# A change to a kernel

A Trainium2 kernel in raw Bass. Each change is traced through the code before it is run; then its result is given, and at the end why.

## The inputs

From the reference program:

~~~python
D_MODEL = 1024
BATCH = 1
SEQ = 256
DEPTH = 2
ATTN_HEAD_DIM = 64
ATTN_HEADS = D_MODEL // (2 * ATTN_HEAD_DIM)
ATTN_WIDTH = ATTN_HEADS * 2 * ATTN_HEAD_DIM
Q_BLOCK = 128
NUM_BUCKETS = 32
MAX_EXACT = NUM_BUCKETS // 2
MAX_DISTANCE = 128
SSD_D_INNER = 2 * D_MODEL
SSD_HEAD_DIM = 64
SSD_HEADS = SSD_D_INNER // SSD_HEAD_DIM
SSD_GROUPS = 4
SSD_D_STATE = 128
SSD_CONV = 4
SSD_CHUNK = 128
SSD_CONV_DIM = SSD_D_INNER + 2 * SSD_GROUPS * SSD_D_STATE
SSD_IN_DIM = 2 * SSD_D_INNER + 2 * SSD_GROUPS * SSD_D_STATE + SSD_HEADS
FFN_DIM = D_MODEL * 7 // 2
N_EXPERTS = 8
TOP_K = 2
NORM_EPS = 1e-6
kernel_name = "hybrid_diffattn_ssd_moe"
_drawn_inputs = setup_inputs
def setup_inputs(seed: int = 0) -> dict:
    key = jax.random.key(seed)
    ks = iter(jax.random.split(key, 40))
    n_even = (DEPTH + 1) // 2
    n_odd = DEPTH // 2
    def nrm(shape, scale):
        return jax.random.normal(next(ks), shape, jnp.float32) * scale
    def gain(shape):
        return 1.0 + nrm(shape, 0.02)
    dt0 = jnp.exp(jax.random.uniform(next(ks), (n_odd, SSD_HEADS), jnp.float32)
                  * (math.log(0.1) - math.log(0.001)) + math.log(0.001))
    dt_bias = dt0 + jnp.log(-jnp.expm1(-dt0))
    a_log = jnp.log(jax.random.uniform(next(ks), (n_odd, SSD_HEADS), jnp.float32, minval=1.0, maxval=16.0))
    return {
        "x": nrm((BATCH, SEQ, D_MODEL), 1.0),
        "rel_bias": nrm((NUM_BUCKETS, ATTN_HEADS), 0.5),
        "norm_mix": gain((DEPTH, D_MODEL)),
        "norm_ffn": gain((DEPTH, D_MODEL)),
        "attn_w_in": nrm((n_even, D_MODEL, 3 * ATTN_WIDTH), D_MODEL ** -0.5),
        "attn_q_gain": gain((n_even, ATTN_HEAD_DIM)),
        "attn_k_gain": gain((n_even, ATTN_HEAD_DIM)),
        "attn_lambda": nrm((n_even, 4, ATTN_HEAD_DIM), 0.1),
        "attn_subln": gain((n_even, 2 * ATTN_HEAD_DIM)),
        "attn_w_out": nrm((n_even, ATTN_WIDTH, D_MODEL), ATTN_WIDTH ** -0.5),
        "ffn_w_gate": nrm((n_even, D_MODEL, FFN_DIM), D_MODEL ** -0.5),
        "ffn_w_up": nrm((n_even, D_MODEL, FFN_DIM), D_MODEL ** -0.5),
        "ffn_w_down": nrm((n_even, FFN_DIM, D_MODEL), FFN_DIM ** -0.5),
        "ssd_w_in": nrm((n_odd, D_MODEL, SSD_IN_DIM), D_MODEL ** -0.5),
        "ssd_conv_w": nrm((n_odd, SSD_CONV, SSD_CONV_DIM), SSD_CONV ** -0.5),
        "ssd_conv_b": nrm((n_odd, SSD_CONV_DIM), 0.02),
        "ssd_dt_bias": dt_bias,
        "ssd_a_log": a_log,
        "ssd_d": gain((n_odd, SSD_HEADS)),
        "ssd_norm": gain((n_odd, SSD_D_INNER)),
        "ssd_w_out": nrm((n_odd, SSD_D_INNER, D_MODEL), SSD_D_INNER ** -0.5),
        "moe_router": nrm((n_odd, D_MODEL, N_EXPERTS), D_MODEL ** -0.5),
        "moe_w_gate": nrm((n_odd, N_EXPERTS, D_MODEL, FFN_DIM), D_MODEL ** -0.5),
        "moe_w_up": nrm((n_odd, N_EXPERTS, D_MODEL, FFN_DIM), D_MODEL ** -0.5),
        "moe_w_down": nrm((n_odd, N_EXPERTS, FFN_DIM, D_MODEL), FFN_DIM ** -0.5),
    }
def setup_inputs(seed=0):
    import zlib
    import numpy as np
    out = dict(_drawn_inputs(seed))
    spreads = {}
    factors = {}
    for name, (base, spread) in spreads.items():
        noise = np.random.default_rng([zlib.crc32(name.encode()), seed]).standard_normal(out[name].shape)
        drawn = base * np.exp(spread * noise) if base else spread * noise
        out[name] = __import__('jax').numpy.asarray(drawn.astype(out[name].dtype))
    for name, factor in factors.items():
        out[name] = (out[name] * factor).astype(out[name].dtype)
    return out
~~~

## The kernel

This version passes the check below. Parts that the changes do not touch are left out, as marked.

~~~python
import math
from contextlib import ExitStack
import numpy as np
import concourse.bass as bass
from concourse import mybir
F32 = mybir.dt.float32
F32R = mybir.dt.float32r
I32 = mybir.dt.int32
ALU = mybir.AluOpType
ACT = mybir.ActivationFunctionType
AX_X = mybir.AxisListType.X
P = 128
D = 1024
KD = D // P
T = 256
# ... lines 16 to 46 left out
NORM_MIX, NORM_FFN, CONV_B, SSD_NORM, SUBLN, Q_GAIN, K_GAIN = 0, 16, 32, 56, 72, 73, 74
# ... lines 48 to 83 left out
def conv_block(i):
    return 16 + 2 * i if i < 4 else 2 * i - 8
class Chain:
    def __init__(self, eng, sem):
        self.eng, self.sem, self.n = eng, sem, 0
# ... lines 89 to 92 left out
class Banks:
# ... lines 94 to 97 left out
    def plan(self, name, bank, tile=None):
        self.at[name] = (bank, self.count[bank], self.fulls[bank], tile)
        self.count[bank] += 1
        self.fulls[bank] += tile is None
    def claim(self, pe, name):
        b, k = self.at[name][:2]
        if k:
            pe.wait_ge(self.free[b], k)
    def finish(self, ins, name):
        assert self.at[name][3] is None
        ins.then_inc(self.full[self.at[name][0]], 1)
# ... lines 109 to 114 left out
    def release(self, ins, name):
        ins.then_inc(self.free[self.at[name][0]], 1)
    def released(self, eng, name):
        b, k = self.at[name][:2]
        eng.wait_ge(self.free[b], k + 1)
# ... lines 120 to 155 left out
def hybrid_trunk(nc, x, rel_bias, norm_mix, norm_ffn, attn_w_in, attn_q_gain, attn_k_gain, attn_lambda,
# ... lines 157 to 166 left out
    with ExitStack() as ctx:
        def sb(name, shape, dt=F32):
            return ctx.enter_context(nc.sbuf_tensor(name, shape, dt))
        def sem(name):
            return ctx.enter_context(nc.semaphore(name))
        cst = sb("cst", [P, NCONST])
        colA = sb("colA", [P, 96])
        colB = sb("colB", [P, 80])
# ... lines 175 to 197 left out
        mem = sb("mem", [P, SLOT_AT + RING * SLOT])
# ... lines 199 to 222 left out
        (xsT, BT, CT, xd, cbm, mix, cvb, wdt, dtv, dta, da, acs, alog, rg) = carve(
            [(16, T), (4, T), (4, T), (2, 2 * 512), (2, T + P), (HPG, T + P), (2, 512), (KD, SH), (TT, SH), (TT, SH),
             (TT, 2 * SH), (TT, SH), (2, SH), (2, T)], *LAYER)
        zr = slot_mem(3).rearrange("p (b t) -> p b t", b=16)
        xr = slot_mem(3)[:, 2048:4096].rearrange("p (b n) -> p b n", b=4)
# ... lines 228 to 257 left out
        def C(name, n=P):
            a, b = CONSTS[name]
            return cst[0:n, a:b]
        bank = [ctx.enter_context(nc.psum_tensor(f"bank{b}", [P, 512], F32)) for b in range(8)]
# ... lines 262 to 267 left out
        B = Banks(full, free, dense_tile_end)
        DENSE_NORM = {("attn_out", 1): 1, ("ffn_down", NC_F - 1): 2}
        CONV_TILES = [("ssd_b", 0), ("ssd_c", 0)] + [("ssd_x", t) for t in range(4)]
        CORE_AT = {("ssd_x", 3): 0, ("ssd_z", 0): 1, ("ssd_z", 1): 2, ("ssd_z", 2): 3}
        B.plan("mix", 2)
        for i in range(4):
            B.plan(("x", i), 4 + i)
        B.plan("rowsB", 4), B.plan("rowsA", 5), B.plan("dcol", 6), B.plan("ubias", 7)
        B.plan(("ms", 0), 6)
        for at in range(28):
            if at in QK_MEAN_AT:
                for hf in range(2):
                    B.plan(("qk_ms", 2 * QK_MEAN_AT[at] + hf), QK_MEAN_BANK[QK_MEAN_AT[at]] + hf)
            if at in SCORES_AT:
                for m in range(2):
                    B.plan(("s", SCORES_AT[at], m), 4 + m)
            if at in TURN_AT:
                B.plan(("at", TURN_AT[at]), 6)
            if at in VALUES_AT:
                B.plan(("o", VALUES_AT[at]), VALUES_BANK[VALUES_AT[at]])
            if at in O_MEAN_AT:
                B.plan(("o_ms", O_MEAN_AT[at]), O_MEAN_BANK[O_MEAN_AT[at]])
            if at % 4 == 0 and at < 24:
                t = at // 4
                for hf in range(2):
                    if t < 4:
                        B.plan(("qk", 2 * t + hf), 2 * (t % 2) + hf, ("attn_k" if t % 2 else "attn_q", t // 2))
                    else:
                        B.plan(("v", 2 * t - 8 + hf), 2 * (t % 2) + hf, ("attn_v", t - 4))
        for b in range(4):
            B.plan(("attn_acc", b), b, ("attn_out", 1) if b == 3 else None)
        B.plan(("ms", 1), 0)
        for c in range(NC_F):
            for hf in range(2):
                B.plan(("g", c, hf), 4 + hf, ("ffn_gate", c)), B.plan(("u", c, hf), 6 + hf, ("ffn_up", c))
        for b in range(4):
            B.plan(("ffn_acc", b), b, ("ffn_down", NC_F - 1) if b == 3 else None)
        B.plan(("ms", 2), 0), B.plan("dt", 1), B.plan("acs", 2)
# ... lines 306 to 313 stand in the diff
                else:
                    B.plan(("conv", 10 + hf), CORE_BANKS[g][hf], CONV_TILES[5])
# ... lines 316 to 328 stand in the diff
            B.plan(("ssd_acc", b), b, ("ssd_out", 3) if b == 3 else None)
        XNAT_BANK = {0: 5, 2: 6, 1: 7, 3: 0}
        B.plan("logits", 4)
        for i, b in XNAT_BANK.items():
            B.plan(("xnat", i), b)
        B.plan("rank", 2), B.plan("list0", 7)
        dense_uses = list(B.count)
        J = Banks(full, free, None)
        for c in range(NC_F):
            J.plan(("g", c), c % 2), J.plan(("hidT", c), 6)
        J.plan(("gather", 0), 1), J.plan(("gather", 1), 3)
        J.plan("list", 7)
# ... lines 341 to 384 left out
        qk_sq, qk_rstd = sem("qk_sq"), sem("qk_rstd")
        lam_dot, lam_exp, lam_ready = sem("lam_dot"), sem("lam_exp"), sem("lam_ready")
        logit_ready, p_ready, attn_ready = sem("logit_ready"), sem("p_ready"), sem("attn_ready")
# ... lines 388 to 394 stand in the diff
        place_ready = sem("place_ready")
        list_ready, this_ready = sem("list_ready"), sem("this_ready")
        in_h_rows, in_hrow = sem("in_h_rows"), sem("in_hrow")
# ... lines 398 to 408 left out
        SOURCE = {
# ... lines 410 to 413 left out
            "ssd_z": lambda t: cols(W_IN, 512 * t), "ssd_x": lambda t: cols(W_IN, DI + 512 * t),
# ... lines 415 to 433 left out
        def _(sp):
# ... lines 435 to 440 left out
            for src, part, r0, c0 in (
                    (norm_ffn.rearrange("i (b p) -> (i b) p", p=P), 1, NORM_FFN, 0),
                    (ssd_conv_b[0].rearrange("(b p) -> b p", p=P), 1, CONV_B, 0),
# ... lines 444 to 461 left out
            def job_tiles(e, job, first):
                for m, (kind, c) in enumerate(ET):
# ... lines 464 to 466 left out
                    elif slot == 3:
                        B.ready(sp, ("y_ms", GROUPS - 1))
# ... lines 469 to 483 left out
        def _(pool):
            B.released(pool, "ubias")
# ... lines 486 to 489 left out
            B.released(pool, ("attn_acc", 3))
# ... lines 491 to 496 left out
            nc.gpsimd.tensor_tensor(wdt[:, :, :], wdt[:, :, :],
                                    colB[:, NORM_MIX + KD:NORM_MIX + 2 * KD].unsqueeze(2).broadcast_to([P, KD, SH]),
                                    ALU.mult).then_inc(wdt_ready, 1)
            pool.wait_ge(in_router, 16)
            nc.gpsimd.tensor_tensor(router[:, :, :], router[:, :, :],
                                    colB[:, NORM_FFN + KD:NORM_FFN + 2 * KD].unsqueeze(2).broadcast_to([P, KD, E]),
                                    ALU.mult).then_inc(router_ready, 1)
            for c in range(NC_F):
                for hf in range(2):
                    pool.wait_ge(gate_silu_done, 2 * c + hf + 1)
# ... lines 507 to 512 stand in the diff
            pool.wait_ge(token_rate, 1)
            pool.dma_start(gain_row, norm_ffn[1:2, :].broadcast_to([P, D])).then_inc(in_gain_row, 16)
            pool.wait_ge(rows_ready, 4)
# ... lines 516 to 518 left out
            def add_rows(job):
# ... lines 520 to 522 left out
                pool.indirect_dma_start(out[0], bass.IndirectOffsetOnAxis(this_token, 0), ynat[0:SLOTS, :], None,
                                        compute_op=ALU.add).then_inc(summed, 16)
# ... lines 525 to 548 left out
        def _(pe):
            def mm(o, lhsT, rhs, start, stop, shared=False):
                return nc.tensor.matmul(o, lhsT, rhs, start=start, stop=stop, skip_group_check=shared)
# ... lines 552 to 567 left out
            B.finish(nc.tensor.transpose(bank[2][:, 0:16], rows[0:16, 1, :], cst[0:16, 0:16]), "mix")
            pe.wait_ge(in_x, 16)
            for i in range(4):
                B.claim(pe, ("x", i))
                for j in range(2):
                    for tt in range(TT):
                        last = nc.tensor.transpose(bank[4 + i][:, j * T + tt * P:j * T + (tt + 1) * P],
                                                   xin[:, tt, (2 * i + j) * P:(2 * i + j + 1) * P], C("ident"))
                B.finish(last, ("x", i))
            def mean_of_sum(n):
                b = B.at["ms", n][0]
                B.claim(pe, ("ms", n))
                pe.wait_ge(in_const, 16)
                pe.wait_ge(sum_ready, n + 1)
                mm(bank[b][:, 0:T], C("mean_d"), sqT[:, 0, :], True, True)
                for tt in range(TT):
                    last = mm(bank[b][:, T + tt:T + tt + 1], sqT[:, 0, tt * P:(tt + 1) * P], C("mean_d")[:, 0:1],
                              True, True)
                B.finish(last, ("ms", n))
            def keep_busy(b, products, width=512, moving=cst):
                for _ in range(products):
                    mm(bank[b][:, 0:width], C("ident"), moving[:, 0:width], True, True)
# ... lines 590 to 604 left out
            def down(acc, tile, first, last_tile, between=None):
                if acc == "attn_acc":
                    act = in2[2 * tile[1]]
                else:
                    act, n = row_input(tile)
                    if tile == ("ffn_down", NC_F - 1):
                        B.claim(pe, ("conv", 0))
# ... lines 612 to 631 left out
            def attention(at):
# ... lines 633 to 646 left out
                if at in QK_MEAN_AT:
                    for hf in range(2):
                        i = 2 * QK_MEAN_AT[at] + hf
                        B.claim(pe, ("qk_ms", i))
                        pe.wait_ge(qk_sq, i + 1)
                        B.finish(mm(bank[B.at["qk_ms", i][0]][:, :], C("mean_hd"), sqb[:, hf, :], True, True), ("qk_ms", i))
                if at in SCORES_AT:
                    h = SCORES_AT[at]
                    pe.wait_ge(qk_done, 4 if h < 4 else 8)
                    for m in range(2):
                        B.claim(pe, ("s", h, m))
                        q, k = qT[HD * m:HD * (m + 1), h, :], kT[HD * m:HD * (m + 1), h, :]
                        mm(bank[4 + m][:, 0:P], q[:, 0:P], k[:, 0:P], True, True)
                        B.finish(mm(bank[4 + m][:, P:P + T], q[:, P:T], k[:, :], True, True), ("s", h, m))
                if at in TURN_AT:
                    h = TURN_AT[at]
                    B.claim(pe, ("at", h))
                    pe.wait_ge(attn_ready, h + 1)
                    for j in range(3):
                        last = nc.tensor.transpose(bank[6][:, j * P:(j + 1) * P], A[:, h % 2, j * P:(j + 1) * P],
                                                   C("anti"))
                    B.finish(last, ("at", h))
                if at in VALUES_AT:
                    b = VALUES_AT[at]
                    B.claim(pe, ("o", b))
                    for tt in range(TT):
                        B.released(pe, ("v", 2 * (b // 2) + tt))
                    for h in (2 * b, 2 * b + 1):
                        B.released(pe, ("at", h))
# ... lines 676 to 678 left out
                    B.finish(last, ("o", b))
                if at in O_MEAN_AT:
                    b = O_MEAN_AT[at]
                    B.claim(pe, ("o_ms", b))
                    pe.wait_ge(o_sq, b + 1)
                    B.finish(mm(bank[O_MEAN_BANK[b]][:, :], C("mean_v"), qT[:, 2 * b:2 * b + 2, :], True, True), ("o_ms", b))
            for t in range(6):
                tile = DT[t]
                for q in range(4):
                    attention(4 * t + q)
                    if q == 0:
                        for i in (2 * t, 2 * t + 1):
                            B.claim(pe, ("qk", i) if t < 4 else ("v", i - 8))
# ... lines 692 to 706 left out
            for tile in DT[DENSE[("ffn_gate", 0)]:DENSE[("ffn_down", NC_F - 1)] + 1]:
# ... lines 708 to 710 left out
                else:
                    b0 = 4 if kind == "ffn_gate" else 6
                    for hf in range(2):
                        B.claim(pe, (kind[4], c, hf))
# ... lines 715 to 718 left out
            def step_products():
                pe.wait_ge(wdt_ready, 1)
                B.claim(pe, "dt")
                for b in range(4):
                    B.released(pe, ("ffn_acc", b))
# ... lines 724 to 727 left out
                B.finish(last, "dt")
            def decay_products():
                B.claim(pe, "acs")
                pe.wait_ge(da_ready, 1)
                columns, by_head = bank[2][:, 0:TT * SH], bank[2][0:2 * SH, TT * SH:TT * SH + T]
                mm(columns[:, 0:SH], C("upto"), da[:, 0, 0:SH], True, True)
                mm(columns[:, SH:2 * SH], C("upto"), da[:, 1, 0:SH], True, False)
                mm(columns[:, SH:2 * SH], C("ones"), da[:, 0, 0:SH], False, True)
                upto_ones = cst[:, CONSTS["upto"][0]:CONSTS["ones"][1]]
                mm(by_head, da[:, 0, :], upto_ones, True, False)
                B.finish(mm(by_head[:, P:T], da[:, 1, :], C("upto"), False, True), "acs")
            def group_inputs(g):
                pe.wait_ge(conv_out, 4 + 2 * g + 2)
                for c in range(TT):
                    B.claim(pe, ("xn", g, c))
                    for b in range(4):
                        last = nc.tensor.transpose(bank[B.at["xn", g, c][0]][:, b * P:(b + 1) * P],
                                                   xsT[:, 4 * g + b, c * P:(c + 1) * P], C("ident"))
# ... lines 746 to 753 stand in the diff
                    B.claim(pe, ("ab", g, half, i))
                    for j in range(2):
                        h = g * HPG + 4 * half + 2 * i + j
                        last = mm(bank[7 - i][:, j * T:(j + 1) * T], pick[:, h:h + 1].broadcast_to([2 * SH, P]),
                                  acsT, True, True)
                    B.finish(last, ("ab", g, half, i))
            def group_output(g):
                for half in range(2):
                    B.claim(pe, ("y", g, half))
# ... lines 763 to 769 left out
                    B.finish(last, ("y", g, half))
            for t, tile in enumerate(CONV_TILES[:-1]):
                banks = (4 + (2 * t) % 4, 5 + (2 * t) % 4)
                for hf in range(2):
                    B.claim(pe, ("conv", 2 * t + hf))
                for q in range(4):
                    if t == 1 and q == 1:
                        mean_of_sum(2)
                    if t == 1 and q == 2:
                        step_products()
                    if t == 2 and q == 0:
# ... lines 781 to 806 stand in the diff
                        B.claim(pe, ("y_ms", g + 1))
                        pe.wait_ge(y_sum, g + 1)
                        B.finish(mm(bank[5 + g][:, 0:T], C("mean_g"), zr[:, 4 * g + 4, :], True, True), ("y_ms", g + 1))
# ... lines 810 to 813 left out
            B.claim(pe, "logits")
            for b in range(4):
                B.released(pe, ("ssd_acc", b))
# ... lines 817 to 821 left out
            B.finish(last, "logits")
            for i in XNAT_BANK:
                B.claim(pe, ("xnat", i))
                for k in range(4):
                    last = nc.tensor.transpose(bank[XNAT_BANK[i]][:, k * P:(k + 1) * P],
                                               xT[:, 4 * (i % 2) + k, (i // 2) * P:(i // 2 + 1) * P], C("ident"))
                B.finish(last, ("xnat", i))
            B.claim(pe, "rank")
            pe.wait_ge(sel_ready, 1)
            sel = oh[:, 2, :]
            mm(bank[2][:, 0:2 * E], C("before"), sel[:, 0:2 * E], True, False)
            mm(bank[2][:, E:2 * E], C("ones"), sel[:, 0:E], False, True)
            mm(bank[2][:, 2 * E:3 * E], C("ones"), sel[:, 0:E], True, False)
            B.finish(mm(bank[2][:, 2 * E:3 * E], C("ones"), sel[:, E:2 * E], False, True), "rank")
            keep_busy(3, 2, T)
            def gather_first():
                pe.wait_ge(place_ready, 1)
                for half in range(2):
                    b = 1 + 2 * half
                    for tt in range(TT):
                        B.released(pe, ("xnat", 2 * tt + half))
# ... lines 843 to 853 left out
            def first_list():
                pe.wait_ge(table_ready, 1)
                B.claim(pe, "list0")
                B.finish(slot_list(), "list0")
# ... lines 858 to 937 left out
        def _(act):
# ... lines 939 to 942 left out
            def logs_and_exps():
                nc.scalar.preload_act_table_set("natural_log_exp_and_others")
# ... lines 945 to 1032 left out
            def silu_gate(c):
                for hf in range(2):
                    B.released(act, ("g", c, hf))
                    fn(sg[:, 2 * (c % 2) + hf, :], sg[:, 2 * (c % 2) + hf, :], ACT.Silu).then_inc(gate_silu_done, 1)
# ... lines 1037 to 1042 left out
            def conv_first_tap(t, halves):
                for i in halves:
                    B.released(act, ("conv", i))
                    if i >= 2:
                        act.wait_ge(conv_out, i - 1)
                    for j in range(2):
                        blk = conv_block(i) + j
                        last = fn(cvb[:, i % 2, j * T:(j + 1) * T], xr[:, i % 4, j * T:(j + 1) * T], ACT.Identity,
                                  bias=colB[:, CONV_B + blk:CONV_B + blk + 1], scale=colA[:, 72 + blk:73 + blk])
                    last.then_inc(conv_first, 1)
            def conv_silu(k):
                act.wait_ge(taps_done, k + 1)
                dest = BT if k < 2 else CT if k < 4 else xsT
                at = 2 * k - (0 if k < 2 else 4 if k < 4 else 8)
                fn(dest[:, at:at + 2, :], cvb[:, k % 2, :], ACT.Silu).then_inc(conv_out, 1)
            def ssd_decays():
# ... lines 1059 to 1062 left out
                fn(dta[:, :, :], dta[:, :, :], ACT.Ln, bias=C("one")).then_inc(sp_ln, 1)
# ... lines 1064 to 1068 left out
            def core(g, half):
                B.released(act, "acs")
                if g:
                    B.ready(act, ("y", g - 1, 1))
                for i in range(2):
                    B.ready(act, ("ab", g, half, i))
# ... lines 1075 to 1080 left out
                    B.release(last, ("ab", g, half, i))
                for i in range(2):
                    B.released(act, ("ab", g, half, i))
                o = mix[:, 4 * half:4 * half + 4, :]
                fn(o, o, ACT.Exp, scale=-1.0).then_inc(dec_ready, 1)
            def gate_silu(groups):
                for g in groups:
                    for hf in range(2):
                        B.released(act, ("z", g, hf))
                    fn(zr[:, 4 * g:4 * g + 4, :], zr[:, 4 * g:4 * g + 4, :], ACT.Silu).then_inc(z_silu, 1)
            def gated_squares(groups):
                for g in groups:
                    act.wait_ge(gated, g + 1)
                    fn(zr[:, 4 * g:4 * g + 4, :], xsT[:, 4 * g:4 * g + 4, :], ACT.Square).then_inc(y_sq, 1)
            def y_rms(g):
                B.ready(act, ("y_ms", g))
                if g >= 2:
                    act.wait_ge(y_ready, g - 1)
                B.release(fn(rg[:, g % 2, :], bank[B.at["y_ms", g][0]][:, 0:T], ACT.Ln, bias=C("eps")), ("y_ms", g))
                B.released(act, ("y_ms", g))
                fn(rg[:, g % 2, :], rg[:, g % 2, :], ACT.Exp, scale=-0.5).then_inc(y_rstd, 1)
            def y_hi(g):
                act.wait_ge(y_ready, g + 1)
                if g in (1, 2):
                    dense_tile_end(act, ("ssd_z", 3))
# ... lines 1106 to 1108 left out
            def constant_columns():
                for name, dest, src in (("rowsB", colB[:, 16:ROWS_B], bank[4][:, 16:ROWS_B]),
                                        ("rowsA", colA[:, :], bank[5][:, 0:96]),
# ... lines 1112 to 1114 left out
                    B.release(nc.scalar.copy(dest, src), name)
            B.ready(act, "mix")
            B.release(nc.scalar.copy(colB[:, 0:16], bank[2][:, 0:16]), "mix")
            B.released(act, "mix")
# ... lines 1119 to 1122 left out
            for n, (kind, t) in enumerate(DT):
# ... lines 1124 to 1139 left out
                    hidden_hi(before[1] + 1)
                if before == ("ssd_c", 0):
                    decay_rows()
                    conv_silu(0)
# ... lines 1144 to 1154 stand in the diff
                    y_rms(0)
                if before == ("ssd_z", 3):
                    logs_and_exps()
                    y_rms(1)
# ... lines 1159 to 1169 left out
                    squares(1)
                if before == ("ffn_down", NC_F - 1):
                    raw_hi(2, 2)
                    raw_hi(2, 3)
# ... lines 1174 to 1186 stand in the diff
                if before == ("ssd_z", 3):
                    gated_squares([2])
                    nc.scalar.preload_act_table(ACT.Silu)
                    gate_silu([3])
                attention(4 * n + 1)
                split(n + 1, 0)
                if before == ("ssd_z", 2):
                    y_hi(0)
                    nc.scalar.preload_act_table(ACT.Silu)
                    gate_silu([2])
                if before == ("ssd_z", 3):
# ... lines 1198 to 1205 left out
                if (kind, t) == ("ffn_up", 0):
                    logs_and_exps()
                    token_rms(1, T + TT)
                    silu_gate(0)
                if (kind, t) == ("ssd_c", 0):
# ... lines 1211 to 1221 stand in the diff
                if n == 0:
                    act.wait_ge(lam_dot, 2)
                    fn(small[:, 22:24], small[:, 20:22], ACT.Exp).then_inc(lam_exp, 1)
                if (kind, t) == ("ffn_down", NC_F - 2):
                    hidden_hi(NC_F - 1)
                if (kind, t) == ("ssd_c", 0):
                    ssd_decays()
                if before in CONV_TILES[1:-2]:
# ... lines 1230 to 1237 stand in the diff
            def router_turns():
                for i, b in XNAT_BANK.items():
                    B.ready(act, ("xnat", i))
                    B.release(nc.scalar.copy(xnat[:, i // 2, (i % 2) * 512:(i % 2 + 1) * 512], bank[b][:, :]), ("xnat", i))
                for tt in range(TT):
                    B.released(act, ("xnat", 2 * tt))
                    B.released(act, ("xnat", 2 * tt + 1))
# ... lines 1245 to 1247 left out
                chain.link(fn(squared, squared, ACT.Ln, bias=C("eps"), scale=1.0 / D))
                fn(cj[:, :, JOBS + 1], squared, ACT.Exp, scale=-0.5).then_inc(token_rate, 1)
            def gathered_first():
                for half in range(2):
                    gather_ready(act, half, 0)
                    for q in range(4):
                        d = 4 * half + q
                        last = fn(hTg[:, 0, d, :], bank[1 + 2 * half][:, q * SLOTS:(q + 1) * SLOTS], ACT.Identity,
                                  scale=colB[:, NORM_FFN + KD + d:NORM_FFN + KD + d + 1])
                    last.then_inc(hg_hi, 1)
            def second_weight():
                act.wait_ge(top_diff, 1)
                fn(tw[:, 1, 0:TT], tw[:, 0, 0:TT], ACT.Exp).then_inc(top_exp, 1)
                nc.scalar.preload_act_table(ACT.Silu)
# ... lines 1262 to 1274 left out
            def job_body(job, first=False):
# ... lines 1276 to 1288 left out
                def silu_gate(c):
# ... lines 1290 to 1292 left out
                    fn(esg[0:SLOTS, c % 2, :], bank[c % 2][0:SLOTS, :], ACT.Silu, scale=this_rate)\
# ... lines 1294 to 1323 left out
        def _(dve):
# ... lines 1325 to 1329 left out
            def take_x(i):
                B.ready(dve, ("x", i))
                B.release(V_.tensor_copy(xT[:, 2 * i:2 * i + 2, :], bank[4 + i][:, :]), ("x", i))
            def bias_and_skip_tables():
# ... lines 1334 to 1336 left out
                ts_(small[0:SH, 0:16], C("pair_of", SH), small[0:SH, 16:17], None, ALU.mult).then_inc(relb_set, 1)
# ... lines 1338 to 1388 left out
            def lam():
                dve.wait_ge(lam_exp, 1)
                link(tt_(small[:, 24:25], small[:, 23:24], small[:, 22:23], ALU.subtract))
                ts_(small[:, 24:25], small[:, 24:25], -LAMBDA_INIT, None, ALU.add).then_inc(lam_ready, 1)
# ... lines 1393 to 1413 left out
            def scale_values(b):
# ... lines 1415 to 1417 left out
                B.release(stt(out=oT[:, pair, :], in0=bank[VALUES_BANK[b]][:, :].rearrange("p (a t) -> p a t", a=2),
                              scalar=small[:, 26:27], in1=qT[:, pair, :], op0=ALU.mult, op1=ALU.mult), ("o", b))
                B.released(dve, ("o", b))
                V_.tensor_copy(small[:, 31:32], small[:, 24:25]).then_inc(o_ready, 1)
            def attention(at):
                if at in O_SCALE_AT and O_SCALE_AT[at] == 0:
                    scale_values(0)
                if at in WEIGHTS_AT:
# ... lines 1426 to 1436 left out
                    for qb in range(2):
                        a, n = qb * P, P + qb * P
                        last = stt(out=A[:, h % 2, a:a + n], in0=L[:, h % 2, 384 + a:384 + a + n],
                                   scalar=s[:, 12 + qb:13 + qb], in1=A[:, h % 2, a:a + n], op0=ALU.mult,
                                   op1=ALU.add)
                    last.then_inc(attn_ready, 1)
                if at in RAW_SCALE_AT:
                    t = RAW_SCALE_AT[at]
                    dve.wait_ge(rstd_ready, 1)
                    for hf in range(2):
# ... lines 1447 to 1453 left out
                        B.release(tt_(out, src, rate, ALU.mult), ("qk", i))
                if at in QK_SCALE_AT:
                    t = QK_SCALE_AT[at]
                    dest, gain = (kT, colB[:, K_GAIN:K_GAIN + 1]) if t % 2 else (qT, small[:, 25:26])
# ... lines 1458 to 1470 left out
            def gate_scale(c):
                dve.wait_ge(rstd_ready, 2)
                for hf in range(2):
                    B.ready(dve, ("g", c, hf))
                    B.release(per_token(two(sg[:, 2 * (c % 2) + hf, :]), two(bank[4 + hf][:, :])), ("g", c, hf))
            def hidden(c):
                for hf in range(2):
# ... lines 1478 to 1481 left out
                    B.release(tt_(hid[:, c % 2, 2 * hf:2 * hf + 2, :],
# ... lines 1483 to 1486 left out
            def step_sizes():
# ... lines 1488 to 1490 left out
                for c in range(TT):
                    last = stt(out=dtv[:, c, :], in0=bank[1][:, c * P:c * P + SH], scalar=rstd[:, T + c:T + c + 1],
                               in1=alog[:, 1, :], op0=ALU.mult, op1=ALU.add)
                B.release(last, "dt")
                B.released(dve, "dt")
                stt(out=dta[:, :, :], in0=dtv[:, :, :], scalar=-1.0, in1=dtv[:, :, :], op0=ALU.mult,
                    op1=ALU.max).then_inc(sp_abs, 1)
            def decays():
                dve.wait_ge(sp_ln, 1)
                link(stt(out=dtv[:, :, :], in0=dtv[:, :, :], scalar=0.0, in1=dta[:, :, :], op0=ALU.max, op1=ALU.add))
# ... lines 1501 to 1506 left out
            def decay_sums():
                dve.wait_ge(acs_hi, 1)
                link(V_.tensor_copy(acs[:, :, :], bank[2][:, 0:TT * SH].rearrange("p (c h) -> p c h", c=TT)))
                B.release(tt_(acsT[SH:2 * SH, :], bank[2][SH:2 * SH, TT * SH:TT * SH + T],
                              acsT[SH:2 * SH, :].bitcast(F32), ALU.subtract), "acs")
            def conv_scale(i):
                dve.wait_ge(rstd_ready, 3)
                B.ready(dve, ("conv", i))
                if i >= 4:
# ... lines 1516 to 1522 stand in the diff
                        blk = conv_block(i) + j
                        o = cvb[:, i % 2, j * T + sh:(j + 1) * T]
                        last = stt(out=o, in0=xr[:, i % 4, j * T:(j + 1) * T - sh],
                                   scalar=colA[:, 24 * tap + blk:24 * tap + blk + 1], in1=o, op0=ALU.mult, op1=ALU.add)
                    if tap < 2:
                        link(last)
                last.then_inc(taps_done, 1)
            def core_inputs(g):
                for c in range(TT):
                    B.ready(dve, ("xn", g, c))
                    if g >= 2 and c == 0:
                        B.ready(dve, ("y", g - 2, 1))
                    B.release(tt_(xd[:, g % 2, c * 512:(c + 1) * 512].rearrange("p (h d) -> p h d", d=HD),
                                  bank[B.at["xn", g, c][0]][:, :].rearrange("p (h d) -> p h d", d=HD),
                                  dtv[:, c, g * HPG:(g + 1) * HPG].unsqueeze(2).broadcast_to([P, HPG, HD]), ALU.mult),
# ... lines 1538 to 1546 stand in the diff
            def skip(g):
                for half in range(2):
                    B.ready(dve, ("y", g, half))
                    for j in range(2):
                        blk = 4 * g + 2 * half + j
                        last = stt(out=xsT[:, blk, :], in0=xsT[:, blk, :], scalar=dcol[:, blk:blk + 1],
                                   in1=bank[1 + half][:, j * T:(j + 1) * T], op0=ALU.mult, op1=ALU.add)
                    B.release(last, ("y", g, half))
            def scale_z(g):
                for hf in range(2):
                    B.ready(dve, ("z", g, hf))
                    at = 4 * g + 2 * hf
                    B.release(per_token(zr[:, at:at + 2, :], two(bank[B.at["z", g, hf][0]][:, :])), ("z", g, hf))
            def gate(groups):
                for g in groups:
                    dve.wait_ge(z_silu, g + 1)
                    for half in range(2):
                        B.released(dve, ("y", g, half))
                    tt_(xsT[:, 4 * g:4 * g + 4, :], xsT[:, 4 * g:4 * g + 4, :], zr[:, 4 * g:4 * g + 4, :],
                        ALU.mult).then_inc(gated, 1)
            def sum_gated(groups):
                for g in groups:
                    dve.wait_ge(y_sq, g + 1)
                    link(tt_(zr[:, 4 * g:4 * g + 2, :], zr[:, 4 * g:4 * g + 2, :], zr[:, 4 * g + 2:4 * g + 4, :], ALU.add))
                    tt_(zr[:, 4 * g, :], zr[:, 4 * g, :], zr[:, 4 * g + 1, :], ALU.add).then_inc(y_sum, 1)
            def ssd_norm(g):
                dve.wait_ge(y_rstd, g + 1)
                for b in range(4):
                    blk = 4 * g + b
                    last = stt(out=xsT[:, blk, :], in0=xsT[:, blk, :],
                               scalar=colB[:, SSD_NORM + blk:SSD_NORM + blk + 1], in1=rg[:, g % 2, :],
# ... lines 1578 to 1588 left out
            raw_lo(0, 1)
            split(0, 1)
            for n, (kind, t) in enumerate(DT):
                before = DT[n - 1]
# ... lines 1593 to 1600 stand in the diff
                    attention(4 * n)
                    split(n, 2)
# ... lines 1603 to 1613 stand in the diff
                if before in (("attn_out", 1), ("ffn_down", NC_F - 1)):
                    acc = "attn_acc" if before[0] == "attn_out" else "ffn_acc"
                    for b in range(3):
                        residual(acc, b)
# ... lines 1618 to 1628 left out
                if before == ("ssd_z", 3):
                    scale_z(3)
                if before in CONV_TILES[1:-1]:
                    i = CONV_TILES.index(before)
                    conv_scale(2 * i)
                    conv_scale(2 * i + 1)
                if before in CONV_TILES[1:-1]:
                    conv_taps(2 * i)
# ... lines 1637 to 1644 stand in the diff
                    raw_lo(DENSE_NORM[before], 2)
                scores(4 * n + 1)
                if n in SPLIT_LAST:
                    attention(4 * n + 1)
# ... lines 1649 to 1651 left out
                    sum_squares(0)
                if before in (("attn_out", 1), ("ffn_down", NC_F - 1)):
                    raw_lo(DENSE_NORM[before], 3)
                if before == ("ssd_z", 1):
# ... lines 1656 to 1663 stand in the diff
                    ssd_norm(2)
                if before == ("ssd_out", 1):
                    ssd_norm(3)
                if n not in SPLIT_LAST:
# ... lines 1668 to 1672 left out
                if before == ("ssd_z", 2):
                    y_lo(0)
                    sum_gated([1])
                if before == ("ssd_z", 3):
# ... lines 1677 to 1688 left out
                if (kind, t) == ("ssd_c", 0):
                    conv_scale(0)
                    conv_scale(1)
                    conv_taps(0)
                    step_sizes()
                if (kind, t) in CORE_AT:
                    core(CORE_AT[kind, t], 0)
# ... lines 1696 to 1706 left out
                if (kind, t) == ("ffn_down", NC_F - 2):
                    hidden_lo(NC_F - 1)
                if (kind, t) == ("ssd_c", 0):
                    decays()
# ... lines 1711 to 1716 stand in the diff
                    gate([2])
                if before == ("ssd_z", 3):
                    gate([3])
            def first_lo(q):
# ... lines 1721 to 1730 left out
            order = C("rank_of")
# ... lines 1732 to 1734 left out
            B.release(V_.tensor_copy(lg_, bank[4][:, 0:TT * P].rearrange("p (t e) -> p t e", e=P)[:, :, 0:E]), "logits")
            B.released(dve, "logits")
# ... lines 1737 to 1747 left out
            link(V_.tensor_reduce(above, beats.rearrange("p n a f -> p n (a f)"), AX_X, ALU.add))
            ts_(oh[:, 2, :], above, 2.0, None, ALU.is_lt).then_inc(sel_ready, 1)
            dve.wait_ge(sel_ready, 1)
            token = C("token").unsqueeze(2).broadcast_to([P, TT, E])
            sign, rest, rest_token, at = (per_expert(tw[:, j, :]) for j in (11, 2, 5, 6))
            ts_(sign, sel, 2.0, -1.0, ALU.mult, ALU.add)
            ts_(rest, sel, -1.0, 1.0, ALU.mult, ALU.add)
# ... lines 1755 to 1759 left out
            link(stt(out=lg2, in0=oh1, scalar=-3e38, in1=lg_, op0=ALU.mult, op1=ALU.add))
# ... lines 1761 to 1766 left out
            link(tt_(at, at, rest, ALU.add))
            place = rj[:, :, 0:E]
            link(tt_(place, at, rest_token, ALU.add))
            def places(job):
                for tt in range(TT):
                    last = ts_(Pm[:, tt, :], C("slot_no"), rj[:, tt, bass.ds(job, 1)], None, ALU.is_equal)
                last.then_inc(place_ready, 1)
            def pass_places():
                link(V_.tensor_reduce(tw[:, 0, E:E + 1], bank[2][:, 2 * E:3 * E], AX_X, ALU.max))
                B.release(ts_(flag[:, 0:1], tw[:, 0, E:E + 1], float(SLOTS), None, ALU.is_gt), "rank")
                B.released(dve, "rank")
# ... lines 1778 to 1784 left out
            def later_places():
                for p in range(1, PASSES):
                    later = rj[:, :, p * E:(p + 1) * E]
                    link(ts_(under, place, float(p * SLOTS), float(T), ALU.is_lt, ALU.mult))
                    link(stt(out=later, in0=place, scalar=-float(p * SLOTS), in1=under, op0=ALU.add, op1=ALU.add))
                V_.memset(rj[:, :, JOBS:JOBS + 1], -1.0)
            def two_weights():
                dve.wait_ge(top_exp, 1)
                link(ts_(den, tw[:, 1, 0:TT], 1.0, None, ALU.add))
# ... lines 1794 to 1796 left out
            def combined_weights():
                tt_(comb, oh1, w1.unsqueeze(2).broadcast_to([P, TT, E]), ALU.mult)
                link(tt_(tmp, oh2, w2.unsqueeze(2).broadcast_to([P, TT, E]), ALU.mult))
                link(tt_(comb, comb, tmp, ALU.add))
# ... lines 1801 to 1805 left out
                V_.tensor_copy(cj[:, :, 0:1], C("token").unsqueeze(2)).then_inc(table_ready, 1)
            def gathered_first():
                for half in range(2):
# ... lines 1809 to 1811 left out
                    for q in range(4):
                        d = 4 * half + q
                        last = stt(out=hTg[:, 1, d, :], in0=bank[b][:, q * SLOTS:(q + 1) * SLOTS],
                                   scalar=colB[:, NORM_FFN + KD + d:NORM_FFN + KD + d + 1],
# ... lines 1816 to 1941 left out
~~~

## The check

Each version is built for the chip and then run in the instruction-level simulator with its race detector on. The run must end, and the outputs must be finite and agree with the reference within bounds. A version can fail by a data race, a semaphore race, a deadlock, NaN or inf, wrong values, a read of memory that it has not written, or a refusal by the build. The simulator fills memory that was never written with NaN and refuses most reads of bytes that still belong to an earlier tile.

## Change 1, to the kernel above

~~~diff
--- before.py
+++ after.py
@@ -306,8 +306,8 @@
         for i in range(10):
             B.plan(("conv", i), 4 + i % 4, CONV_TILES[i // 2])
         CORE_BANKS = [(0, 3), (4, 5), (0, 3), (4, 5)]
+        TURNED_BANK = [(1, 4), (1, 0), (1, 4), (1, 0)]
         for g in range(GROUPS):
-            B.plan(("xn", g, 0), 7), B.plan(("cb", g), 6), B.plan(("xn", g, 1), 1)
             for hf in range(2):
                 if g:
                     B.plan(("z", g - 1, hf), CORE_BANKS[g][hf], ("ssd_z", g - 1))
@@ -316,13 +316,15 @@
             if g:
                 for half in range(2):
                     B.plan(("y", g - 1, half), 1 + half)
-            for half in range(2):
-                for i in range(2):
-                    B.plan(("ab", g, half, i), 7 - i)
-        B.plan(("y_ms", 0), 0)
+            for i in range(2):
+                B.plan(("ab", g, 0, i), 7 - i)
+            B.plan(("xn", g, 0), TURNED_BANK[g][0]), B.plan(("cb", g), 2), B.plan(("xn", g, 1), TURNED_BANK[g][1])
+            for i in range(2):
+                B.plan(("ab", g, 1, i), 7 - i)
         B.plan(("z", 3, 0), 6, ("ssd_z", 3)), B.plan(("z", 3, 1), 7, ("ssd_z", 3))
         for half in range(2):
             B.plan(("y", 3, half), 1 + half)
+        B.plan(("y_ms", 0), 0)
         for g in range(1, GROUPS):
             B.plan(("y_ms", g), 4 + g)
         for b in range(4):
@@ -388,7 +390,7 @@
         o_sq, o_rstd, o_ready, o_hi, o_lo = sem("o_sq"), sem("o_rstd"), sem("o_ready"), sem("o_hi"), sem("o_lo")
         sp_abs, sp_ln, a_exp, da_ready, acs_hi = (sem(n) for n in (
             "sp_abs", "sp_ln", "a_exp", "da_ready", "acs_hi"))
-        conv_first, conv_out = sem("conv_first"), sem("conv_out")
+        conv_first, conv_first_late, conv_out = sem("conv_first"), sem("conv_first_late"), sem("conv_out")
         dec_ready, m_ready = sem("dec_ready"), sem("m_ready")
         z_silu, gated, y_sq, y_sum, y_rstd, y_ready = (sem(n) for n in ("z_silu", "gated", "y_sq", "y_sum", "y_rstd", "y_ready"))
         top_diff, top_exp, sel_ready, flag_ready = (sem(n) for n in ("top_diff", "top_exp", "sel_ready", "flag_ready"))
@@ -507,6 +509,15 @@
                     s_ = sg[:, 2 * (c % 2) + hf, :].rearrange("p (a t) -> p a t", a=2)
                     nc.gpsimd.tensor_tensor(s_, s_, rstd[:, 0:T].unsqueeze(1).broadcast_to([P, 2, T]),
                                             ALU.mult).then_inc(gate_scaled, 1)
+            for i in range(8, 12):
+                B.released(pool, ("conv", i))
+                pool.wait_ge(conv_out, i - 1)
+                for j in range(2):
+                    blk = conv_block(i) + j
+                    last = nc.gpsimd.tensor_scalar(cvb[:, i % 2, j * T:(j + 1) * T], xr[:, i % 4, j * T:(j + 1) * T],
+                                                   colA[:, 72 + blk:73 + blk], colB[:, CONV_B + blk:CONV_B + blk + 1],
+                                                   ALU.mult, ALU.add)
+                last.then_inc(conv_first_late, 1)
             for i in XNAT_BANK:
                 B.released(pool, ("xnat", i))
             pool.dma_start(out[0].rearrange("(a p) n -> p a n", p=P), xnat[:, :, :]).then_inc(summed, 16)
@@ -746,8 +757,8 @@
                     B.finish(last, ("xn", g, c))
                     if c == 0:
                         B.claim(pe, ("cb", g))
-                        mm(bank[6][:, 0:T], BT[:, g, 0:P], CT[:, g, :], True, True)
-                        B.finish(mm(bank[6][:, T:T + P], BT[:, g, P:T], CT[:, g, P:T], True, True), ("cb", g))
+                        mm(bank[2][:, 0:T], BT[:, g, 0:P], CT[:, g, :], True, True)
+                        B.finish(mm(bank[2][:, T:T + P], BT[:, g, P:T], CT[:, g, P:T], True, True), ("cb", g))
             def spread(g, half):
                 B.released(pe, "acs")
                 for i in range(2):
@@ -781,26 +792,27 @@
                         decay_products()
                     project(tile, banks, q, 2 if t == 0 else None)
             for tile, g in CORE_AT.items():
-                group_inputs(g)
                 for hf in range(2):
                     B.claim(pe, ("z", g - 1, hf) if g else ("conv", 10 + hf))
                 for q in range(4):
                     project(tile, CORE_BANKS[g], q)
                     if q == 0 and g:
                         group_output(g - 1)
+                    if q == 1:
+                        group_inputs(g)
                     if q % 2 == 0:
                         spread(g, q // 2)
-            B.claim(pe, ("y_ms", 0))
-            pe.wait_ge(y_sq, 1)
-            for b in range(4):
-                last = mm(bank[0][:, 0:T], C("mean_g"), zr[:, b, :], b == 0, b == 3)
-            B.finish(last, ("y_ms", 0))
             for hf in range(2):
                 B.claim(pe, ("z", 3, hf))
             for q in range(4):
                 project(("ssd_z", 3), (6, 7), q)
                 if q == 0:
                     group_output(3)
+                    B.claim(pe, ("y_ms", 0))
+                    pe.wait_ge(y_sq, 1)
+                    for b in range(4):
+                        last = mm(bank[0][:, 0:T], C("mean_g"), zr[:, b, :], b == 0, b == 3)
+                    B.finish(last, ("y_ms", 0))
             def mean_of_next_group(g):
                 def at(q):
                     if q == 0 and g < GROUPS - 1:
@@ -1144,11 +1156,14 @@
                 if before in CONV_TILES[1:-1]:
                     i = CONV_TILES.index(before)
                     conv_silu(2 * i - 1)
-                    conv_first_tap(i, (2 * i, 2 * i + 1))
-                if before == ("ssd_x", 3):
-                    conv_first_tap(5, (10,))
+                    if i < 4:
+                        conv_first_tap(i, (2 * i, 2 * i + 1))
+                if before == ("ssd_x", 2):
+                    logs_and_exps()
                 if before == ("ssd_z", 1):
                     nc.scalar.preload_act_table(ACT.Silu)
+                    conv_silu(10)
+                    conv_silu(11)
                     gate_silu([0, 1])
                     logs_and_exps()
                 if before == ("ssd_z", 2):
@@ -1174,13 +1189,8 @@
                     squares(2)
                 if before == ("ssd_x", 3):
                     nc.scalar.preload_act_table(ACT.Silu)
+                    conv_silu(8)
                     conv_silu(9)
-                    conv_first_tap(5, (11,))
-                    logs_and_exps()
-                if before == ("ssd_z", 0):
-                    nc.scalar.preload_act_table(ACT.Silu)
-                    conv_silu(10)
-                    conv_silu(11)
                     logs_and_exps()
                 if before == ("ssd_z", 2):
                     gated_squares([1])
@@ -1211,11 +1221,10 @@
                     logs_and_exps()
                     token_rms(2, T + TT)
                     conv_first_tap(0, (0, 1))
-                if (kind, t) == ("ssd_x", 3):
-                    conv_silu(8)
-                    logs_and_exps()
                 if (kind, t) in CORE_AT:
                     core(CORE_AT[kind, t], 0)
+                if before == ("ssd_z", 1):
+                    gated_squares([0])
                 attention(4 * n + 2)
                 split(n + 1, 1)
                 attention(4 * n + 3)
@@ -1230,8 +1239,6 @@
                     conv_silu(2 * CONV_TILES.index(before))
                 if (kind, t) in CORE_AT:
                     core(CORE_AT[kind, t], 1)
-                if before == ("ssd_z", 1):
-                    gated_squares([0])
                 if before == ("ssd_z", 3):
                     gated_squares([3])
                     logs_and_exps()
@@ -1516,7 +1523,10 @@
                     dve.wait_ge(taps_done, i - 3)
                 B.release(per_token(two(xr[:, i % 4, :]), two(bank[B.at["conv", i][0]][:, :])), ("conv", i))
             def conv_taps(i):
-                dve.wait_ge(conv_first, i + 1)
+                if i < 8:
+                    dve.wait_ge(conv_first, i + 1)
+                else:
+                    dve.wait_ge(conv_first_late, i - 7)
                 for tap in range(3):
                     sh = 3 - tap
                     for j in range(2):
@@ -1538,9 +1548,10 @@
                               ("xn", g, c))
                     if c == 0:
                         B.ready(dve, ("cb", g))
-                        B.release(tt_(cbm[:, g % 2, :], bank[6][:, 0:T + P],
+                        B.release(tt_(cbm[:, g % 2, :], bank[2][:, 0:T + P],
                                       cst[:, CONSTS["upto"][0]:CONSTS["upto_again"][1]], ALU.mult), ("cb", g))
             def core(g, half):
+                B.released(dve, ("cb", g))
                 dve.wait_ge(dec_ready, 2 * g + half + 1)
                 o = mix[:, 4 * half:4 * half + 4, :]
                 tt_(o, o, cbm[:, g % 2, :].unsqueeze(1).broadcast_to([P, 4, T + P]), ALU.mult).then_inc(m_ready, 1)
@@ -1593,8 +1604,11 @@
                 scores(4 * n)
                 if before == ("ssd_c", 0):
                     decay_sums()
-                if (kind, t) in CORE_AT:
-                    core_inputs(CORE_AT[kind, t])
+                if before == ("ssd_x", 3):
+                    conv_scale(10)
+                    conv_scale(11)
+                if before[0] == "ssd_z" and before[1] < 3:
+                    scale_z(before[1])
                 if before in CORE_AT:
                     core(CORE_AT[before], 1)
                 if n in SPLIT_LAST:
@@ -1603,11 +1617,6 @@
                 else:
                     split(n, 2)
                     attention(4 * n)
-                if before == ("ssd_x", 3):
-                    conv_scale(10)
-                    conv_scale(11)
-                if before[0] == "ssd_z" and before[1] < 3:
-                    scale_z(before[1])
                 if n == 0:
                     bias_and_skip_tables()
                     raw_lo(0, 2)
@@ -1637,8 +1646,9 @@
                 if before == ("ssd_x", 3):
                     conv_taps(9)
                 if before == ("ssd_z", 0):
-                    conv_taps(10)
                     conv_taps(11)
+                if before in CORE_AT:
+                    skip(CORE_AT[before])
                 if before == ("ssd_out", 0):
                     sum_gated([3])
                 if before in (("attn_out", 1), ("ffn_down", NC_F - 1)):
@@ -1656,8 +1666,8 @@
                     gate([0])
                 if before == ("ssd_z", 2):
                     ssd_norm(0)
-                if before in CORE_AT:
-                    skip(CORE_AT[before])
+                if (kind, t) in CORE_AT:
+                    core_inputs(CORE_AT[kind, t])
                 if before == ("ssd_z", 3):
                     ssd_norm(1)
                 if before == ("ssd_out", 0):
@@ -1711,6 +1721,8 @@
                     conv_taps(1)
                 if before in CONV_TILES[1:-2]:
                     conv_taps(2 * CONV_TILES.index(before) + 1)
+                if before == ("ssd_x", 3):
+                    conv_taps(10)
                 if before == ("ssd_z", 1):
                     gate([1])
                 if before == ("ssd_z", 2):
~~~

### Trace

1. The hunks in order.
- Plan: `xn(g,0)` moves from bank 7 to 1, `cb` from 6 to 2, `xn(g,1)` from 1 to 4, 0, 4, 0. They are planned between the two halves of `ab`. `y_ms 0` is planned after `("y", 3, half)`.
- New semaphore `conv_first_late`.
- Pool: first taps of conv 8 to 11, reading `xr`, `colA`, `colB` and writing `cvb`.
- PE: `cb` products into `bank[2]`; `group_inputs(g)` moved to q == 1; the `y_ms 0` products moved into tile z3, q == 0.
- ACT: first taps only for i < 4; `conv_silu(8)`, `(9)` in iteration z0; `(10)`, `(11)` in z2; `gated_squares([0])` between `core(3,0)` and `core(3,1)`; table loads moved.
- DVE: `conv_taps` waits on the new semaphore for i >= 8; `cbm` is read from `bank[2]`; `core` gets a wait; `conv_scale(10/11)` and `scale_z` come earlier, `skip` earlier, `core_inputs` later, `conv_taps(10)` at the end of iteration z0.

2. Does the PE use each bank in plan order? `claim` waits on a per-bank count, so a swap would break it. PE at core tile g: claim the tile's banks, q0, y(g-1), ab(g,0), q1, xn(g,0), cb(g), xn(g,1), q2, ab(g,1), q3.
- Bank 1: dt, xn(0,0), y(0,0), xn(1,0), y(1,0), xn(2,0), y(2,0), xn(3,0), y(3,0).
- Bank 2: acs, cb(0), y(0,1), cb(1), ..., cb(3), y(3,1).
- Bank 4: conv 8, xn(0,1), z(0,0), xn(2,1), z(2,0).
- Bank 0: conv 10, xn(1,1), z(1,0), xn(3,1), y_ms 0.
- Banks 7 and 6: conv 7 and 6, all ab pairs, then z(3).
The plan lists them in the same order. `fulls` counts only entries without a tile, and each of those has one `finish`, so the `ready` values agree too.

3. Can a start flag hit an open group? Tiles x3 and z1 accumulate in banks 0 and 3, with the second turn in bank 4. Tiles z0 and z2 use 4 and 5, with the turn in bank 0. Tile z3 uses 6 and 7, with `y_ms 0` in bank 0. No turn or `cb` product shares a bank with an open tile. The two `cb` products cover disjoint columns and both overwrite.

4. Pool first taps. Operands are SBUF only, with [P,1] scalars; no PSUM is touched. `cvb[:, i % 2]` was last read by `conv_silu(i-2)`, and `pool.wait_ge(conv_out, i - 1)` needs i-1 silus, indices 0 to i-2: for i = 8, seven (0..6); for i = 11, ten (0..9). That closes the overwrite if ACT keeps silu order: 7 in x3, 8 and 9 in z0, 10 and 11 in z2. It does.
`xr[:, i % 4]` is written by `conv_scale(i)`, whose release is `B.released(pool, ("conv", i))`. `colA` and `colB` come from ACT copies before any `conv_out`, and the Trainium skill states that ACT's queue is strict FIFO.
Only the j = 1 instruction increments. Each Q7 core runs its share in order and completion needs all eight cores, so its completion covers j = 0.

5. Semaphore counts. `conv_first` now gets 8 increments from ACT, and i < 8 waits i+1. `conv_first_late` gets 4 from Pool, waited as i-7 = 1, 2, 3, 4. Neither has two engines incrementing it. `conv_taps` on DVE runs 8 (x3), 9 (z0), 10 (end of z0), 11 (z1), so `taps_done` keeps its index order.

6. Does anything overwrite `xr` too early? `zr` has 16 blocks of 256 columns, and `xr` lies at columns 2048 to 4095, which are `zr` blocks 8 to 15. `scale_z(0)` and `(1)` write blocks 0 to 7. `scale_z(2)` writes blocks 8 to 11 in iteration z3, after `conv_taps(8)` and `(9)`, which waited for Pool. `scale_z(3)` comes after `conv_taps(11)`. `conv_scale(10)` waits `taps_done >= 7`, thus conv 6 is finished with `xr[2]`. Closed.

7. Which orders did the old banks supply for free? `cb` in bank 6 preceded `ab(g,0,1)`, so `dec_ready` implied that `cbm` was written. That is gone; `B.released(dve, ("cb", g))` replaces it for the same-engine read after write.
Old `xn(g,1)` in bank 1 preceded y(g,0); now `xd`'s second half is not covered by that claim. Lines 763-769 of `group_output` are left out, but the m product it consumes comes from `core`, issued on DVE after `core_inputs(g)`, and DVE is strict FIFO, so an `m_ready` wait covers `xd`. `mix` is DVE's output, so such a wait must already protect it.
`xd[:, g % 2]` reuse keeps `B.ready(dve, ("y", g - 2, 1))`. `mix` reuse keeps ACT's wait on y(g-1,1).

8. Deadlock, tile x3 (g = 0). DVE: conv_scale 8, 9, taps 8, core_inputs(0), core(0,0). Taps 8 needs silu 6, done in x2. PE xn(0,1) needs conv 8 released, already done; xn(0,0) needs dt; cb(0) needs acs. ACT core(0,0) needs the q0 spread only. No cycle.

9. Tile z0. DVE: conv_scale 10 and 11 (tile x3 ends without them), core(0,1), taps 9, skip(0), core_inputs(1), core(1,0), taps 10. ACT first does silu 8 and 9; silu 9 needs taps 9, which needs ACT `core(0,1)` from x3. PE group_output(0) needs core(0,1). PE xn(1,0) and cb(1) claim banks 1 and 2 from y(0), released by skip(0), which now precedes core_inputs(1). xn(1,1) needs conv 10 released. Closed.

10. Tiles z1 and z2. z1: scale_z(0), core(1,1), taps 11 (Pool needs silu 9, done in z0), skip(1), core_inputs(2), with conv_out 10 met; xn(2,1) needs z(0,0) released. z2: ACT silu 10 and 11 need taps 11 from z1, and gate_silu([0,1]) needs scale_z(1), first on DVE. PE group_inputs(3) then has conv_out 12. DVE gate([0]) precedes core_inputs(3) and needs only z_silu 1. ACT gated_squares([0]) needs gate([0]), which needs nothing after ACT core(3,0). ACT then does core(3,1). Closed.

11. Tile z3. PE claims banks 6 and 7 after ACT core(3,1), runs q0, then y(3) needs DVE core(3,1), preceded by scale_z(2) only. `y_ms 0` then needs y_sq 1 (z2) and xn(3,1) released. ACT y_rms(0) waits for this; DVE skip(3) comes before ssd_norm(0), and y(3) is finished before y_ms 0, so no ring forms. gated_squares([1]) then serves sum_gated([1]), y_hi(0) follows ssd_norm(0), and gate_silu([2]) serves gate([2]).

12. Weight splits. PE q1 needs parts made in ACT's previous iteration by `split(n+1, 1)`; the visible `split(n, 2)` precedes core_inputs on DVE. Where `SPLIT_LAST` places the rest is left out, but group_inputs now needs only q0 and q1, and core_inputs waits on nothing from q2. The `dense_uses` consumer is also left out; it takes its counts from the plan.

13. Tables: `logs_and_exps` precedes core(0,0) after silu 7, and follows silu 9 and gate_silu([0,1]). Every Silu in z0 and z2 comes after the Silu preload. Closed.

14. No fault is found. The riskiest access is Pool's write of `cvb`, closed by `pool.wait_ge(conv_out, i - 1)`. Next is the `cbm` read in `core`, closed by its new wait. The remaining doubt is in the unseen `group_output` and split lines. The forecast is that the version passes.

Verdict before the run: it passes the check (chance of passing: 86 in 100).

### Result

The version passed the check. It also gave the right result on a Trainium2 chip.

## Why change 1 passed

A near version failed with a data race:

~~~text
RaceCondition: Single-core race (core 0)
READ(mem) without proper synchronization with prior op WRITE(mem) which is DVE instruction #453, but this READ is only synchronized with DVE instructions through #448.
Prior Instruction I-11270 : DVE TensorTensor wait:S[full2]>=6 out=[dt.float32@mem_set+10240:[[34816, 128], [1, 384]]] in=[dt.float32@bank2_set:[[512, 128], [1, 384]], dt.float32@cst_set+896:[[1532, 128], [1, 384]]] op=AluOpType.mult  update:S[free2]++1
[cut]
~~~

From that version to this one:

~~~diff
--- before.py
+++ after.py
@@ -1552,4 +1552,5 @@
                                       cst[:, CONSTS["upto"][0]:CONSTS["upto_again"][1]], ALU.mult), ("cb", g))
             def core(g, half):
+                B.released(dve, ("cb", g))
                 dve.wait_ge(dec_ready, 2 * g + half + 1)
                 o = mix[:, 4 * half:4 * half + 4, :]
~~~

The place most likely to break is `cbm`. DVE writes it in `core_inputs(g)` and reads it in `core(g, half)`.

Before the change `cb` sat in bank 6, claimed just before `("ab", g, 0, 1)`. That claim waited for DVE's release of `cb`, so ACT's `dec_ready` already implied a written `cbm`. Now `cb` is in bank 2 and the first `ab` pair is issued before `group_inputs(g)`. `dec_ready` for half 0 therefore says nothing about `cbm`.

`B.released(dve, ("cb", g))` restores the order: it waits for the increment that the writing instruction itself makes on completion.

The near version lacks only this line. Its message names the prior write: I-11270, DVE instruction #453, a product of `bank2` and `cst` of 384 columns into `mem`, with `update:S[free2]++1`. That is the `cbm` product. The read is synchronized only through #448. The reader is not named; it is likely the `tt_` in `core`.

The deciding rule is in the Trainium skill's VectorE page: the DRAIN does not make a same-engine read-after-write safe. The message enforces it. The near version on a chip: not run.

The trace in hindsight. The forecast was right. Step 7 decided it: it names the order that bank 6 supplied through `dec_ready` and the wait that replaces it.

Step 10 is false where it says gate([0]) "needs only z_silu 1": `gate` also has `B.released(dve, ("y", g, half))`. `skip(0)`, issued in iteration z0, makes those releases, so no ring follows.

Step 7's cover of `xd` and `mix` rests on lines of `group_output` left out ("must already protect it" is a guess). Step 12 rests on unseen splits, and on an unseen user of `dense_uses`. The pass settles these for the simulator, and the one correct chip run shows no harm there.

To carry over. When a product moves to another PSUM bank or later in the issue order, list each wait that the old bank's claim implied, including one between a write and a read on the same VectorE queue, and find the wait that now replaces it.
